# A change to a kernel

A Trainium2 kernel in Tile for eight cores. Each change is traced through the code before it is run; then its result is given, and at the end why.

## The inputs

From the reference program:

~~~python
D_MODEL = 1024
BATCH = 1
SEQ = 1024
DEPTH = 2
CHUNK = 64
HEAD_DIM = 64
A_HEADS = 8
A_KV_HEADS = 2
A_GROUP = A_HEADS // A_KV_HEADS
A_WINDOW = 128
A_LEFT_CHUNKS = A_WINDOW // CHUNK - 1
ROPE_THETA = 500000.0
ROT_DIM = HEAD_DIM // 4
B_HEADS = 8
B_LEFT_CHUNKS = 8
MAX_REL = 128
N_REL = 2 * MAX_REL + 1
A_Q = A_HEADS * HEAD_DIM
A_KV = A_KV_HEADS * HEAD_DIM
B_W = B_HEADS * HEAD_DIM
QKV_WIDTH = A_Q + 2 * A_KV + 3 * B_W
MIX_WIDTH = A_Q + B_W
QKV_SPLITS = (A_Q, A_Q + A_KV, A_Q + 2 * A_KV, A_Q + 2 * A_KV + B_W, A_Q + 2 * A_KV + 2 * B_W)
D_FF = 2816
CONV_W = 3
PLE_DIM = 256
EPS = 1e-6
NEG_INF = -1e30
kernel_name = "hybrid_swa_sink_chunk_relpos_convffn_ple"
_drawn_inputs = setup_float32
def setup_float32(seed: int = 0) -> dict:
    key = jax.random.key(0)
    ks = jax.random.split(key, 20)
    f32 = jnp.float32
    nrm = lambda k, shape, scale: jax.random.normal(k, shape, f32) * scale
    gain = lambda k, shape: 1.0 + 0.02 * jax.random.normal(k, shape, f32)
    return {
        "x": nrm(ks[0], (BATCH, SEQ, D_MODEL), 1.0),
        "p": nrm(ks[1], (DEPTH, BATCH, SEQ, PLE_DIM), 1.0),
        "attn_norm": gain(ks[2], (DEPTH, D_MODEL)),
        "w_qkv": nrm(ks[3], (DEPTH, D_MODEL, QKV_WIDTH), D_MODEL ** -0.5),
        "a_q_norm": gain(ks[4], (DEPTH, HEAD_DIM)),
        "a_k_norm": gain(ks[5], (DEPTH, HEAD_DIM)),
        "a_sinks": nrm(ks[6], (DEPTH, A_HEADS), 0.5),
        "b_q_norm": gain(ks[7], (DEPTH, HEAD_DIM)),
        "b_k_norm": gain(ks[8], (DEPTH, HEAD_DIM)),
        "b_rel_bias": nrm(ks[9], (DEPTH, N_REL, B_HEADS), 0.5),
        "w_o": nrm(ks[10], (DEPTH, MIX_WIDTH, D_MODEL), MIX_WIDTH ** -0.5),
        "ffn_norm": gain(ks[11], (DEPTH, D_MODEL)),
        "w_up": nrm(ks[12], (DEPTH, D_MODEL, 2 * D_FF), D_MODEL ** -0.5),
        "conv_w": nrm(ks[13], (DEPTH, CONV_W, 2 * D_FF), CONV_W ** -0.5),
        "conv_b": nrm(ks[14], (DEPTH, 2 * D_FF), 0.02),
        "w_down": nrm(ks[15], (DEPTH, D_FF, D_MODEL), D_FF ** -0.5),
        "ple_norm": gain(ks[16], (DEPTH, D_MODEL)),
        "w_ple_gate": nrm(ks[17], (DEPTH, D_MODEL, D_MODEL), D_MODEL ** -0.5),
        "w_ple_proj": nrm(ks[18], (DEPTH, PLE_DIM, D_MODEL), PLE_DIM ** -0.5),
    }
def setup_float32(seed=0):
    import zlib
    import numpy as np
    out = dict(_drawn_inputs(seed))
    spreads = {}
    factors = {'attn_norm': 8.0,
     'a_q_norm': 8.0,
     'a_k_norm': 8.0,
     'a_sinks': 8.0,
     'b_q_norm': 8.0,
     'b_k_norm': 8.0,
     'ffn_norm': 3.129,
     'conv_b': 3.12,
     'ple_norm': 47.288}
    for name, (base, spread) in spreads.items():
        noise = np.random.default_rng([zlib.crc32(name.encode()), seed]).standard_normal(out[name].shape)
        drawn = base * np.exp(spread * noise) if base else spread * noise
        out[name] = __import__('jax').numpy.asarray(drawn.astype(out[name].dtype))
    for name, factor in factors.items():
        out[name] = (out[name] * factor).astype(out[name].dtype)
    return out
def setup_inputs():
    return {k: jnp.asarray(v).astype(jnp.bfloat16) for k, v in setup_float32(0).items()}
~~~

## The kernel

This version passes the check below. Parts that the changes do not touch are left out, as marked.

~~~python
import numpy as np
import concourse.bass as bass
from concourse import mybir
from concourse.masks import make_identity
BF = mybir.dt.bfloat16
F16 = mybir.dt.float16
F32 = mybir.dt.float32
ALU = mybir.AluOpType
ACTF = mybir.ActivationFunctionType
AX = mybir.AxisListType
EIGHT = ("core_a", "core_b", "hbm")
GROUPS = [list(range(8))]
D = 1024
S = 1024
NT = 8
FF = 2816
FC = 352
QW = 2304
EPS = 1e-6
NEG = -1e30
PIECES = tuple((256 * i, 256) for i in range(4))
HOFF = (0, 768, 512, 1280, 640, 1792)
def input_shard_spec():
    return {
        "p": (None, None, EIGHT, None),
        "a_sinks": (None, EIGHT),
        "b_rel_bias": (None, None, EIGHT),
        "w_down": (None, EIGHT, None),
    }
def rope_tables():
    half = 8
    inv = (500000.0 ** (-np.arange(half, dtype=np.float32) * np.float32(2.0 / 16))).astype(np.float32)
    ang = np.arange(S, dtype=np.float32)[:, None] * inv[None, :]
    c = np.cos(ang.astype(np.float64)).astype(np.float32)
    s = np.sin(ang.astype(np.float64)).astype(np.float32)
    t = np.concatenate([c, c, -s, s], axis=1)
    return np.ascontiguousarray(t.reshape(NT, 128, 32).transpose(1, 0, 2).reshape(128, NT * 32))
def kernel(tc, ins, outs):
    nc = tc.nc
    out = outs[0]
    x, p = ins["x"], ins["p"]
    w_qkv, w_o, w_up, w_down = ins["w_qkv"], ins["w_o"], ins["w_up"], ins["w_down"]
    w_gate, w_proj = ins["w_ple_gate"], ins["w_ple_proj"]
    pid = nc.sync.partition_id()
    kvh = pid // 4
    rope_dram = nc.inline_tensor(rope_tables(), name="rope_tab")
    from contextlib import ExitStack
    es = ExitStack()
    with es:
        cst = es.enter_context(tc.sbuf_pool(name="cst", bufs=1))
        wp = es.enter_context(tc.sbuf_pool(name="wp", bufs=1))
        big = es.enter_context(tc.sbuf_pool(name="big", bufs=1))
        wk = es.enter_context(tc.sbuf_pool(name="wk", bufs=2))
        dr = es.enter_context(tc.tile_pool(name="dr", bufs=1, space=bass.MemoryType.DRAM))
        def load(o, i, eng=None):
            return (eng or nc.sync).dma_start(out=o, in_=i)
        wqkv = [None, None]
        def load_wqkv(l):
            t = wp.tile([128, 8, 384], BF, name="wqkv", tag="wqkv")
            for j, off in enumerate(HOFF):
                o = off + (kvh if j in (2, 4) else pid) * 64
                load(t[:, :, j * 64:(j + 1) * 64],
                     w_qkv[l, :, bass.ds(o, 64)].rearrange("(k p) c -> p k c", p=128))
            wqkv[l] = t
        xown = cst.tile([128, D], BF, name="xown")
        load(xown[:], x[0, bass.ds(pid * 128, 128), :])
        vrow = cst.tile([52, 128], BF, name="vrow")
        vload = lambda j, nm: load(vrow[16 * j:16 * j + 16, :], ins[nm].rearrange("l (k p) -> (l k) p", p=128))
        vload(0, "attn_norm")
        load_wqkv(0)
        warm = cst.tile([128, 1], F32, name="warm")
        nc.vector.memset(warm[:], 0.0)
        nc.scalar.activation(warm[:], warm[:], ACTF.Exp)
        ident = cst.tile([128, 128], BF, name="ident")
        make_identity(nc, ident[:])
        identh = cst.tile([128, 128], F16, name="identh")
        nc.vector.tensor_copy(out=identh[:], in_=ident[:])
        identf = cst.tile([128, 128], F32, name="identf")
        nc.vector.tensor_copy(out=identf[:], in_=ident[:])
        mhalf = cst.tile([128, 8], F32, name="mhalf")
        nc.vector.memset(mhalf[:], -0.5)
        maskA = cst.tile([128, 256], F32, name="maskA")
# ... lines 83 to 86 left out
        gT = cst.tile([128, 52], F32, name="gT")
        sA = []
        for j in range(2):
            sA.append(cst.tile([128, 257], F32, name="sA%d" % j))
        crow = cst.tile([16, FC], BF, name="crow")
        cwT = cst.tile([128, 3, 16], F32, name="cwT")
        weights = {}
        def load_wo(l):
            t = wp.tile([128, 8, D], BF, name="wo", tag="wo")
            for j in range(2):
                load(t[64 * j:64 * j + 64, :, :], w_o[l, 512 * j:512 * j + 512, :].rearrange("(r q) d -> q r d", q=64))
            weights["wo", l] = t
        def load_up(l):
            t = wp.tile([128, 8, 2, FC], BF, name="wup", tag="wup")
            for j in range(2):
                load(t[:, :, j, :], w_up[l, :, bass.ds(pid * FC + j * FF, FC)].rearrange("(k p) c -> p k c", p=128))
            weights["up", l] = t
        def load_down(l):
            t = wp.tile([128, 3, D], BF, name="wdn", tag="wdn")
            load(t[:, 0:2, :], w_down[l, 0:256, :].rearrange("(i q) d -> q i d", q=128))
            load(t[0:96, 2, :], w_down[l, 256:352, :])
            weights["dn", l] = t
        def load_gate(l):
            t = wp.tile([128, 8, D], BF, name="wg", tag="wg")
            for j in range(2):
                load(t[:, 4 * j:4 * j + 4, :], w_gate[l, 512 * j:512 * j + 512, :].rearrange("(k q) d -> q k d", q=128))
            weights["gate", l] = t
        def load_proj(l):
            t = wp.tile([128, 2, D], BF, name="wpj", tag="wpj")
            load(t[:], w_proj[l].rearrange("(k q) d -> q k d", q=128))
            weights["proj", l] = t
            pr = wk.tile([128, 256], BF, name="prow")
            load(pr[:], p[l, 0, :, :])
            weights["p", l] = pr
        h = cst.tile([128, D], F32, name="h")
        def rstd_from(ss_ap, n):
            r = wk.tile([128, 8], F32, name="rstd")
            nc.gpsimd.tensor_tensor(r[:, 0:n], ss_ap, mhalf[:, 0:n], op=ALU.pow)
            return r
        def gather_x():
            xT = wk.tile([128, 8, 128], BF, name="xTo", tag="hT")
            jk = wk.tile([128, D], BF, name="jkx", tag="hn", bufs=1)
            ssx = wk.tile([128, 1], F32, name="ssx", bufs=1)
            nc.scalar.activation(jk[:], xown[:], ACTF.Square, accum_out=ssx[:])
            with tc.psum_pool(name="psx", bufs=1, reuse_waits="tile") as ps:
                for j in range(2):
                    tp = ps.tile([128, 4, 128], BF, name="tpx", tag="tp", bufs=2)
# ... lines 134 to 136 left out
                tpv = ps.tile([128, 16], BF, name="tpv")
# ... lines 138 to 140 left out
            with tc.psum_pool(name="psw", bufs=1, reuse_waits="tile") as ps:
                filler(ps, "w", 1, 9)
            hnT = [big.tile([128, 8, 2, 128], BF, name="ag", tag="ag%d" % c) for c in range(4)]
            with tc.collective(replica_groups=GROUPS, shared_outs=[d[:] for d in hnT] + [sall[:]], sems=5) as cc:
                incs = [cc.remote_dma_broadcast_einops(hnT[c][:], xT[:, 2 * c:2 * c + 2, :], remote_sem=cc.sems[c],
                                                       repeat="R p k t -> S p R k t") for c in range(4)]
                incs.append(cc.remote_dma_broadcast_einops(sall[:], ssx[:], remote_sem=cc.sems[4], repeat="R p f -> S p (R f)"))
                for c in range(4):
                    cc.wait_inc(cc.sems[c], incs[c], acquire=[hnT[c][:]])
                cc.wait_inc(cc.sems[4], incs[4], acquire=[sall[:]])
            whl = big.tile([128, 8, 640], BF, name="whl", tag="psend")
            wv = whl[:, :, 512:640].bitcast(F16)
# ... lines 153 to 160 left out
            prep.extend((whl, wv))
            return hnT
        prep = []
        grow = cst.tile([128, 2, 2, 32], F32, name="grow")
        ropeg = cst.tile([128, 2, NT, 2, 32], F32, name="ropeg")
        nsink = cst.tile([128, 2], F32, name="nsink")
        biasB = [cst.tile([128, 640], F32, name="biasB%d" % l) for l in range(2)]
        scr0 = big.tile([128, 2 * S + 1280], F16, name="scr0", tag="precv")
        hk = [scr0[:, 2 * S + 640 * l:2 * S + 640 * l + 640].bitcast(BF) for l in range(2)]
        sall = cst.tile([128, 8], F32, name="sall")
        def filler(ps, tag, bufs, n):
            if n:
                f = ps.tile([128, 512], F32, name="fill", tag=tag, bufs=bufs)
                for i in range(n):
                    nc.tensor.matmul(f[:], identh[:], fsrc[:], start=True, stop=True)
        fsrc = cst.tile([128, 512], F16, name="fsrc")
        nc.gpsimd.memset(fsrc[:], 0.5)
        rx = cst.tile([128, 8], F32, name="rx")
        ex = cst.tile([128, 8], F32, name="ex")
        gA = cst.tile([128, 8], F32, name="gA")
        def attention(l, hnT, after_setup=None):
            L0 = l == 0
            nh = 2 if L0 else 1
            QT = F32 if L0 else F16
            ysend = big.tile([128, 8, 128], F16, name="ysend", tag="ysend")
            yrecv = big.tile([128, 8, 128], F16, name="yrecv", tag="yrecv")
            with tc.psum_pool(name="psa%d" % l, bufs=1, reuse_waits="tile") as ps, \
                    tc.sbuf_pool(name="pa%d" % l, bufs=2, reuse_waits="tile") as pa, \
                    tc.manual_schedule(engines={mybir.EngineType.PE, mybir.EngineType.Activation,
                                                mybir.EngineType.DVE, mybir.EngineType.Pool}):
                vsb = pa.tile([128, 8, 128], F16, name="vsb", bufs=1)
                if L0:
                    kk = scr0[:, 0:2 * S].rearrange("p (c s) -> p c s", c=2)
                else:
                    kk = big.tile([128, nh, S], F16, name="kk", tag="precv")
# ... lines 196 to 203 left out
                def qkv(j, mid=None):
                    mm = ps.tile([128, 2, 512], F32, name="mm", tag="w", bufs=2)
                    for u in range(2):
                        t = 2 * j + u
                        if u and mid is not None:
                            tqk(mid)
                        hx = lambda k: hnT[k // 2][:, t, k % 2, :]
                        if L0:
                            for k in range(8):
# ... lines 213 to 227 left out
                    sq = pa.tile([128, 2, 256], F32, name="sq", bufs=2)
                    nc.scalar.activation(sq[:], mm[:, :, 0:256], ACTF.Square)
                    qraw = pa.tile([128, 2, 256], F32, name="qraw", bufs=2)
# ... lines 231 to 234 left out
                    s8 = pa.tile([128, 2, 4], F32, name="s8")
                    nc.vector.tensor_reduce(out=s8[:], in_=sq[:].rearrange("p t (h d) -> p t h d", h=4), op=ALU.add, axis=AX.X)
                    s8b = pa.tile([128, 2, 4], F32, name="s8b")
                    nc.vector.tensor_tensor(s8b[:], s8[:], ex[:, 2 * j:2 * j + 2].unsqueeze(2).broadcast_to([128, 2, 4]), op=ALU.add)
                    r8 = pa.tile([128, 8], F32, name="r8")
                    nc.gpsimd.tensor_tensor(r8[:], s8b[:].rearrange("p t h -> p (t h)"), mhalf[:], op=ALU.pow)
                    raw[j] = (qraw, r8)
                def norm(j):
                    qraw, r8 = raw.pop(j)
                    qn = pa.tile([128, 2, 4, 64], QT, name="qn")
# ... lines 245 to 247 left out
                    t1 = pa.tile([128, 2, 2, 16], F32, name="t1")
                    t2 = pa.tile([128, 2, 2, 16], F32, name="t2")
                    rp = lambda c0, c1: rt[:, 2 * j:2 * j + 2, :, c0:c1]
                    eng = nc.gpsimd if j == 3 else nc.vector
                    eng.tensor_tensor(t1[:], qa, rp(0, 16), op=ALU.mult)
# ... lines 253 to 256 left out
                def tqk(j):
                    qn = tqs.pop(j)
                    tq = ps.tile([128, 2, 2, 128], QT, name="tq", tag=("pt0", "pt1", "y", "y")[j], bufs=1)
# ... lines 260 to 262 left out
                    qt = pa.tile([128, nh, 2, 128], F16, name="qt", bufs=4)
                    kc = lambda c: kk[:, c, 256 * j:256 * j + 256].rearrange("p (u t) -> p u t", u=2)
                    gq, gk = gT[:, 48 + 2 * l:49 + 2 * l], gT[:, 49 + 2 * l:50 + 2 * l]
                    nc.scalar.activation(kc(0), tq[:, 1, :, :], ACTF.Copy, scale=gk)
# ... lines 267 to 273 left out
                def geom(t):
                    nb, na = min(t + 1, 5), min(t + 1, 2)
                    return nb, (t + 1 - nb) * 128, nb * 128, na, (t + 1 - na) * 128, 256 - na * 128
                terms = [(0, 0), (1, 0), (0, 1)] if L0 else [(0, 0)]
                nt = len(terms)
                def scoresB(t, withA):
                    qt = qts[t // 2][:, :, t % 2, :]
                    nb, k0, kw, na, ka0, a0 = geom(t)
                    sp = ps.tile([128, 1024], F32, name="sp", tag="w", bufs=2)
                    sa = ps.tile([128, 256], F32, name="sa", tag="tq", bufs=1) if withA else None
                    for i, (u, v) in enumerate([(0, min(kw, 512))] + ([(512, kw)] if kw > 512 else [])):
                        for c, (qc, kc) in enumerate(terms):
                            nc.tensor.matmul(sp[:, u:v], qt[64:128, qc, :], kk[64:128, kc, k0 + u:k0 + v], start=(c == 0), stop=(c == nt - 1))
                            if withA and i == 0:
                                nc.tensor.matmul(sa[:, a0:256], qt[0:64, qc, :], kk[0:64, kc, ka0:ka0 + na * 128], start=(c == 0), stop=(c == nt - 1))
                    sm[t] = (sp, sa) if withA else sp
                def scoresA(t):
                    qt = qts[t // 2][:, :, t % 2, :]
                    nb, k0, kw, na, ka0, a0 = geom(t)
                    sa = ps.tile([128, 256], F32, name="sa", tag="tq", bufs=1)
                    for c, (qc, kc) in enumerate(terms):
                        nc.tensor.matmul(sa[:, a0:256], qt[0:64, qc, :], kk[0:64, kc, ka0:ka0 + na * 128], start=(c == 0), stop=(c == nt - 1))
                    sm[t] = (sm[t], sa)
                def softmax(t):
# ... lines 298 to 302 left out
                    negm = pa.tile([128, 2], F32, name="negm")
                    z = pa.tile([128, 2], F32, name="z", bufs=3)
                    sBs = pa.tile([128, 640], F32, name="sBs")
# ... lines 306 to 310 left out
                    pB = pa.tile([128, 640], F16, name="pB", bufs=3)
                    pA = pa.tile([128, 257], F16, name="pA", bufs=3)
# ... lines 313 to 315 left out
                def diag(t):
                    pB, pA, z = sm[t]
                    dg = pa.tile([128, 2, 128], F16, name="dg", bufs=3)
                    rz = pa.tile([128, 2], F32, name="rz")
                    nc.vector.reciprocal(rz[:], z[:])
                    nc.gpsimd.tensor_tensor(dg[:], identh[:].unsqueeze(1).broadcast_to([128, 2, 128]),
                                            rz[:].unsqueeze(2).broadcast_to([128, 2, 128]), op=ALU.mult)
                    sm[t] = (pB, pA, dg)
                def pt_t(t):
                    nb, k0, kw, na, ka0, a0 = geom(t)
                    pB, pA, dg = sm[t]
                    pts = pa.tile([128, 7, 128], F16, name="pts", bufs=3)
# ... lines 328 to 330 left out
                    for i, (lo, hi) in enumerate(((0, hb), (hb, nb + na))):
                        pt = ps.tile([128, 4, 128], F32, name="pt%d" % i, tag="pt%d" % i, bufs=1)
# ... lines 333 to 340 left out
                def pv(t):
                    nb, k0, kw, na, ka0, a0 = geom(t)
                    pts = sm.pop(t)
                    y = ps.tile([128, 128], F32, name="y", tag="y", bufs=1)
                    for b in range(na):
                        nc.tensor.matmul(y[0:64, :], vsb[:, t + 1 - na + b, 0:64], pts[:, nb + b, :], start=(b == 0), stop=(b == na - 1))
                    for b in range(nb):
                        nc.tensor.matmul(y[64:128, :], vsb[:, t + 1 - nb + b, 64:128], pts[:, b, :], start=(b == 0), stop=(b == nb - 1))
                    nc.scalar.copy(ysend[:, t, :], y[:])
# ... lines 350 to 367 left out
                for it in range(8):
# ... lines 369 to 374 left out
                    if it == 4:
                        tqk(3)
                        filler(ps, "pt1", 1, 4)
                    if not withA:
                        scoresA(it)
                    softmax(it)
                    if it == 0:
                        if not L0:
                            norm(2)
                        filler(ps, "pt1", 1, 5)
                    if it == 1:
                        if not L0:
                            norm(3)
                        tqk(2)
                        filler(ps, "pt1", 1, 5)
                    if it == 2:
                        if L0:
                            norm(3)
                        filler(ps, "y", 1, 4)
                diag(7)
                with tc.collective(replica_groups=GROUPS, shared_outs=[yrecv[:]], sems=1) as cc:
                    pt_t(6)
                    pv(5)
                    pt_t(7)
                    pv(6)
                    pv(7)
                    inc = cc.remote_dma_broadcast_einops(yrecv[:], ysend[:], remote_sem=cc.sems[0], rearrange="R p S t -> S p R t")
                    fold(False, weights["up", l].rearrange("p k j c -> p k (j c)"), 16 + 8 * l)
                    filler(ps, "w", 2, 8)
                    if after_setup is not None:
                        after_setup(ps)
                    cc.wait_inc(cc.sems[0], inc, acquire=[yrecv[:]])
            return yrecv
        def conv_params(ps):
            for i in range(3):
                w = min(128, FC - i * 128)
                tpc = ps.tile([128, 16], BF, name="tpc", tag="tq", bufs=1)
                nc.tensor.transpose(tpc[0:w, :], crow[:, i * 128:i * 128 + w], ident[0:16, 0:16])
                nc.vector.tensor_scalar_mul(out=cwT[0:w, i, 0:16:2], in0=tpc[0:w, 0:16:2], scalar1=0.5)
                nc.vector.tensor_copy(out=cwT[0:w, i, 1:16:2], in_=tpc[0:w, 1:16:2])
        def fold(eng_act, w3, gcol):
            for k in range(8):
                if eng_act:
                    nc.scalar.activation(w3[:, k, :].bitcast(F16), w3[:, k, :], ACTF.Copy, scale=gT[:, gcol + k:gcol + k + 1])
                else:
                    nc.vector.tensor_scalar_mul(out=w3[:, k, :].bitcast(F16), in0=w3[:, k, :], scalar1=gT[:, gcol + k:gcol + k + 1])
        sf = cst.tile([128, 1], F32, name="sf")
        isf = cst.tile([128, 1], F32, name="isf")
        def token1(l, yrecv):
            wo = weights["wo", l]
            ss = wk.tile([128, 4], F32, name="ss4")
            hT = wk.tile([128, 8, 128], F16, name="hT", tag="hT")
            res = [big.tile([128, 8, 2, 128], F16, name="ag", tag="ag%d" % c) for c in range(4)]
            pr, wpj = weights["p", l], weights["proj", l]
            pj = big.tile([128, D], F32, name="pj", tag="pj")
            with tc.psum_pool(name="pso%d" % l, bufs=1, reuse_waits="tile") as ps, \
                    tc.manual_schedule(engines={mybir.EngineType.PE, mybir.EngineType.Activation,
                                                mybir.EngineType.DVE, mybir.EngineType.Pool}), \
                    tc.collective(replica_groups=GROUPS, shared_outs=[d[:] for d in res], sems=4) as cc:
                for i, (c0, n) in enumerate(PIECES):
                    sl = slice(c0, c0 + n)
                    o = ps.tile([128, 512], F32, name="o", tag="o", bufs=3)
# ... lines 437 to 439 left out
                    jk = wk.tile([128, 512], BF, name="jk")
                    nc.scalar.activation(jk[:, 0:n], h[:, sl], ACTF.Square, accum_out=ss[:, i:i + 1])
                s0 = wk.tile([128, 1], F32, name="s0")
                nc.vector.tensor_reduce(out=s0[:], in_=ss[:, 0:3], op=ALU.add, axis=AX.X)
                s1 = wk.tile([128, 1], F32, name="s1")
                nc.vector.tensor_scalar(out=s1[:], in0=s0[:], scalar1=ss[:, 3:4], scalar2=float(D * EPS), op0=ALU.add, op1=ALU.add)
                r = rstd_from(s1[:], 1)
                hn = wk.tile([128, D], F16, name="hn", tag="hn", bufs=1)
                tps = [ps.tile([128, 4, 128], F16, name="tp", tag="tp%d" % (q // 2), bufs=1) if q % 2 == 0 else None for q in range(4)]
                filler(ps, "fill", 1, 10)
                incs = []
                for q in range(4):
                    sl = slice(256 * q, 256 * q + 256)
# ... lines 453 to 456 left out
                for q in range(4):
# ... lines 458 to 461 left out
                    eng(hT[:, 2 * q:2 * q + 2, :], tp[:, 2 * (q % 2):2 * (q % 2) + 2, :])
                    incs.append(cc.remote_dma_broadcast_einops(res[q][:], hT[:, 2 * q:2 * q + 2, :], remote_sem=cc.sems[q],
                                                               repeat="R p k t -> S p R k t"))
                tpp = ps.tile([128, 2, 128], BF, name="tpp", tag="tp0")
                for k in range(2):
                    nc.tensor.transpose(tpp[:, k, :], pr[:, k * 128:(k + 1) * 128], ident[:])
                pT = wk.tile([128, 2, 128], BF, name="pT")
                nc.vector.tensor_copy(out=pT[:], in_=tpp[:])
                nc.vector.tensor_scalar_mul(out=sf[:], in0=r[:, 0:1], scalar1=32.0)
                s2 = wk.tile([128, 1], F32, name="s2")
                nc.vector.tensor_scalar_mul(out=s2[:], in0=r[:, 0:1], scalar1=64.0)
                nc.vector.reciprocal(isf[:], s2[:])
                for j in range(2):
                    sl = slice(512 * j, 512 * j + 512)
                    o = ps.tile([128, 512], F32, name="o", tag="o", bufs=3)
                    for k in range(2):
                        nc.tensor.matmul(o[:], pT[:, k, :], wpj[:, k, sl], start=(k == 0), stop=(k == 1))
                    nc.scalar.mul(pj[:, sl], o[:], 0.5)
                filler(ps, "fill", 1, 5)
                fold(False, weights["gate", l], 32 + 8 * l)
                if l == 0:
                    fold(True, wqkv[1], 8)
                for q in range(4):
                    cc.wait_inc(cc.sems[q], incs[q], acquire=[res[q][:]])
            return res, pj
        def ffn(l, hnT):
            wup, wdn = weights["up", l], weights["dn", l]
            with tc.psum_pool(name="psf%d" % l, bufs=1, reuse_waits="tile") as ps, \
                    tc.sbuf_pool(name="pf%d" % l, bufs=2, reuse_waits="tile") as pf, \
                    tc.manual_schedule(engines={mybir.EngineType.PE, mybir.EngineType.Activation,
                                                mybir.EngineType.DVE, mybir.EngineType.Pool}):
                act = pf.tile([128, 3, S], F16, name="act", bufs=1)
                u16 = []
                for i in range(6):
                    ut = pf.tile([128, 2 + S], F16, name="u16_%d" % i, bufs=1)
                    nc.gpsimd.memset(ut[:, 0:2], 0.0)
                    u16.append(ut)
                order = [(i, part) for i in range(3) for part in range(2)]
                wid = [128, 128, 96]
                hcs = {}
                def mms(i, part, hf, pt, k):
                    w = wid[i]
                    nc.tensor.matmul(pt[0:w, :], wup[:, k, part, i * 128:i * 128 + w].bitcast(F16),
                                     hnT[k // 2][:, 4 * hf:4 * hf + 4, k % 2, :], start=(k == 0), stop=(k == 7))
                def post(i, part, hf, pt):
                    w = wid[i]
                    u = u16[2 * i + part]
                    lo = 512 * hf
                    c = lambda tap: cwT[0:w, i, l * 6 + tap * 2 + part:l * 6 + tap * 2 + part + 1]
                    b = cwT[0:w, i, 12 + l * 2 + part:13 + l * 2 + part]
                    nc.scalar.copy(u[0:w, 2 + lo:2 + lo + 512], pt[0:w, :])
                    h0 = pf.tile([128, 512], F32, name="hc0", bufs=2)
                    nc.scalar.activation(h0[0:w, :], pt[0:w, :], ACTF.Identity, bias=b, scale=c(2))
                    h1 = pf.tile([128, 512], F32, name="hc1", bufs=2)
                    nc.vector.scalar_tensor_tensor(h1[0:w, :], u[0:w, 1 + lo:513 + lo], c(1), h0[0:w, :], op0=ALU.mult, op1=ALU.add)
                    h2 = pf.tile([128, 512], F32 if part else F16, name="hc2_%d" % part, bufs=3)
                    nc.vector.scalar_tensor_tensor(h2[0:w, :], u[0:w, lo:512 + lo], c(0), h1[0:w, :], op0=ALU.mult, op1=ALU.add)
                    hcs[i, part, hf] = h2
                def glu(i, hf):
                    w = wid[i]
                    lo = 512 * hf
                    a2, g2 = hcs.pop((i, 0, hf)), hcs.pop((i, 1, hf))
                    th = pf.tile([128, 512], F32, name="th")
                    nc.scalar.activation(th[0:w, :], g2[0:w, :], ACTF.Tanh, scale=0.5)
                    sg = pf.tile([128, 512], F16, name="sg")
                    nc.vector.scalar_tensor_tensor(sg[0:w, :], th[0:w, :], 1.0, g2[0:w, :], op0=ALU.add, op1=ALU.mult)
                    nc.gpsimd.tensor_tensor(act[0:w, i, lo:lo + 512], sg[0:w, :], a2[0:w, :], op=ALU.mult)
                snd = big.tile([128, 4, 8, 256], F16, name="psend", tag="psend")
                def down(t, d0, nd):
                    pt = ps.tile([128, 512], F32, name="u", tag="u", bufs=8)
                    n = 256 * nd
                    for i in range(3):
                        w = wid[i]
                        nc.tensor.matmul(pt[:, 0:n], act[0:w, i, t * 128:(t + 1) * 128], wdn[0:w, i, 256 * d0:256 * d0 + n], start=(i == 0), stop=(i == 2))
                    dst, src = snd[:, d0:d0 + nd, t, :], pt[:, 0:n].rearrange("p (d f) -> p d f", d=nd)
                    if (t + d0 // 2) % 2 == 0:
                        nc.scalar.copy(dst, src)
                    else:
                        nc.vector.tensor_copy(out=dst, in_=src)
                seq = [(*key, 0) for key in order] + [(*key, 1) for key in order]
                first = seq[:3]
                pts = {key: ps.tile([128, 512], F32, name="u", tag="u", bufs=8) for key in first}
                for k in range(8):
                    for key in first:
                        mms(*key, pts[key], k)
                pend = []
                for key in seq:
                    (i, part, hf) = key
                    if key in pts:
                        pt = pts[key]
                    else:
                        pt = ps.tile([128, 512], F32, name="u", tag="u", bufs=8)
                        for k in range(8):
                            mms(i, part, hf, pt, k)
                    post(i, part, hf, pt)
                    if part == 0 and pend:
                        glu(*pend.pop())
                    if part == 1:
                        pend.append((i, hf))
                recv = big.tile([128, 4, 8, 256], F16, name="precv", tag="precv")
                with tc.collective(replica_groups=GROUPS, shared_outs=[recv[:]], sems=4) as cc:
                    for t in range(2):
                        for dh in range(2):
                            down(t, 2 * dh, 2)
                    glu(*pend.pop())
                    for t in range(2, 4):
                        for dh in range(2):
                            down(t, 2 * dh, 2)
                    incs = []
                    for dh in range(4):
                        for t in range(4, 8):
                            down(t, dh, 1)
                        incs.append(cc.remote_dma_broadcast_einops(recv[:, dh], snd[:, dh], remote_sem=cc.sems[dh],
                                                                   rearrange="R p S f -> S p R f"))
                    for dh in range(4):
                        cc.wait_inc(cc.sems[dh], incs[dh], acquire=[recv[:, dh]])
            return recv
        def token2(l, recv, pj):
            wg = weights["gate", l]
            ss = wk.tile([128, 4], F32, name="ss4")
            ss4 = wk.tile([128, 4], F32, name="ss4b")
            hT = wk.tile([128, 8, 128], F16, name="hT", tag="hT")
            hT2 = wk.tile([128, 8, 128], F16, name="hT", tag="hT")
            if l == 0:
                res = [big.tile([128, 8, 2, 128], F16, name="ag", tag="ag%d" % c) for c in range(4)]
                mv = wk.tile([128, 1], F32, name="mv")
            else:
                oall = big.tile([128, 4, 8, 256], BF, name="oall", tag="psend")
                res = [oall[:, c] for c in range(4)]
                obs = [big.tile([128, 256], BF, name="ob", tag="ob%d" % c) for c in range(4)]
            with tc.psum_pool(name="psg%d" % l, bufs=1, reuse_waits="tile") as ps, \
                    tc.manual_schedule(engines={mybir.EngineType.PE, mybir.EngineType.Activation,
                                                mybir.EngineType.DVE, mybir.EngineType.Pool}), ExitStack() as cst_:
                cc = cst_.enter_context(tc.collective(replica_groups=GROUPS, shared_outs=([d[:] for d in res] + [sall[:]]) if l == 0 else [oall[:]],
                                                      sems=5 - l))
                filler(ps, "o", 2, 5)
                gs = [ps.tile([128, 256], F32, name="g", tag="g%d" % q, bufs=1) for q in range(4)]
                hss = {}
                def red(i):
                    c0, n = PIECES[i]
                    sl = slice(c0, c0 + n)
                    o = ps.tile([128, 512], F32, name="o", tag="o", bufs=2)
                    for r in range(8):
                        nc.tensor.matmul(o[:, 0:n], identh[:], recv[:, i, r, :], start=(r == 0), stop=(r == 7))
                    nc.vector.tensor_tensor(h[:, sl], o[:, 0:n], h[:, sl], op=ALU.add)
                    hs = wk.tile([128, 256], F16, name="hs", bufs=4)
                    nc.vector.tensor_scalar_mul(out=hs[:], in0=h[:, sl], scalar1=sf[:, 0:1])
                    hss[i] = hs
                def sqr(i):
                    c0, n = PIECES[i]
                    jk = wk.tile([128, 512], BF, name="jk")
                    nc.scalar.activation(jk[:, 0:n], h[:, c0:c0 + n], ACTF.Square, accum_out=ss[:, i:i + 1])
                def trp(i):
                    c0, n = PIECES[i]
                    hs = hss[i]
                    tp = ps.tile([128, 4, 128], F16, name="tp", tag="tp", bufs=2)
                    for k in range(n // 128):
                        nc.tensor.transpose(tp[:, k, :], hs[:, k * 128:k * 128 + 128], identh[:])
                    nc.scalar.copy(hT[:, c0 // 128:(c0 + n) // 128, :], tp[:, 0:n // 128, :])
                def gate(ks, q):
                    for k in ks:
                        nc.tensor.matmul(gs[q][:], hT[:, k, :], wg[:, k, 256 * q:256 * q + 256].bitcast(F16), start=(k == 0), stop=(k == 7))
                red(0)
                red(1)
                trp(0)
                sqr(0)
                red(2)
                trp(1)
                sqr(1)
                for q in range(4):
                    gate(range(0, 2), q)
                red(3)
                trp(2)
                sqr(2)
                for q in range(4):
                    gate(range(2, 4), q)
                trp(3)
                sqr(3)
                s0 = wk.tile([128, 1], F32, name="s0")
                nc.vector.tensor_reduce(out=s0[:], in_=ss[:, 0:3], op=ALU.add, axis=AX.X)
                s1 = wk.tile([128, 1], F32, name="s1")
                nc.vector.tensor_scalar(out=s1[:], in0=s0[:], scalar1=ss[:, 3:4], scalar2=float(D * EPS), op0=ALU.add, op1=ALU.add)
                r = rstd_from(s1[:], 1)
                fac = wk.tile([128, 1], F32, name="fac")
                nc.vector.tensor_tensor(fac[:], r[:, 0:1], isf[:], op=ALU.mult)
                if l == 0:
                    sn = wk.tile([128, 1], F32, name="sn")
                    nc.vector.tensor_scalar_mul(out=sn[:], in0=r[:, 0:1], scalar1=32.0)
                    sn2 = wk.tile([128, 1], F32, name="sn2")
                    nc.vector.tensor_tensor(sn2[:], sn[:], sn[:], op=ALU.mult)
                for q in range(4):
                    gate(range(4, 8), q)
                filler(ps, "o", 2, 5 if l == 0 else 0)
                incs = []
                ths = []
                for q in range(4):
                    th = wk.tile([128, 256], F32, name="thg", bufs=4)
                    nc.scalar.activation(th[:], gs[q][:], ACTF.Tanh, scale=fac[:, 0:1])
                    ths.append(th)
                for q in range(4):
                    sl = slice(256 * q, 256 * q + 256)
                    pg = wk.tile([128, 256], F32, name="pg")
                    nc.vector.scalar_tensor_tensor(pg[:], ths[q][:], 1.0, pj[:, sl], op0=ALU.add, op1=ALU.mult)
                    if l == 0:
                        nc.vector.tensor_tensor(h[:, sl], h[:, sl], pg[:], op=ALU.add)
                        hs = wk.tile([128, 256], F16, name="hs", bufs=4)
                        nc.vector.tensor_scalar_mul(out=hs[:], in0=h[:, sl], scalar1=sn[:, 0:1])
                        tp = ps.tile([128, 4, 128], F16, name="tp", tag="tp", bufs=2)
                        for k in range(2):
                            nc.tensor.transpose(tp[:, k, :], hs[:, k * 128:k * 128 + 128], identh[:])
                        nc.scalar.copy(hT2[:, 2 * q:2 * q + 2, :], tp[:, 0:2, :])
                        filler(ps, "o", 2, 3)
                        jk = wk.tile([128, 512], BF, name="jk")
                        nc.scalar.activation(jk[:, 0:256], h[:, sl], ACTF.Square, accum_out=ss4[:, q:q + 1])
                        incs.append(cc.remote_dma_broadcast_einops(res[q][:], hT2[:, 2 * q:2 * q + 2, :], remote_sem=cc.sems[q],
                                                                   repeat="R p k t -> S p R k t"))
                    else:
                        nc.vector.tensor_tensor(obs[q][:], h[:, sl], pg[:], op=ALU.add)
                        incs.append(cc.remote_dma_broadcast_einops(res[q], obs[q][:], remote_sem=cc.sems[q], repeat="R p f -> S p R f"))
                if l == 0:
                    sh = wk.tile([128, 1], F32, name="sh")
                    nc.vector.tensor_reduce(out=sh[:], in_=ss4[:], op=ALU.add, axis=AX.X)
                    nc.vector.scalar_tensor_tensor(mv[:], sh[:], float(D * EPS), sn2[:], op0=ALU.add, op1=ALU.mult)
                    incs.append(cc.remote_dma_broadcast_einops(sall[:], mv[:], remote_sem=cc.sems[4], repeat="R p f -> S p (R f)"))
                    filler(ps, "o", 2, 8)
                for q in range(4):
                    cc.wait_inc(cc.sems[q], incs[q], acquire=[res[q][:] if l == 0 else res[q]])
                if l == 0:
                    cc.wait_inc(cc.sems[4], incs[4], acquire=[sall[:]])
            if l == 0:
                return res
            for q in range(4):
                load(out[0].rearrange("(r q) d -> q r d", q=128)[:, :, 256 * q:256 * q + 256], res[q])
        def load_rest(l, hnT):
            for c in range(4):
                last = load(gdram[4 * l + c:4 * l + c + 1, :], hnT[c][0:1, 0, 0, 0:8].bitcast(BF) if l else hnT[c][0:1, 0, 0, 0:8])
            with tc.issue_after(last.ins):
                load_wo(l)
                if l == 0:
                    load(crow[0:12, :], ins["conv_w"].rearrange("l t (q c) -> (l t q) c", q=2)[:, bass.ds(pid * FC, FC)])
                    load(crow[12:16, :], ins["conv_b"].rearrange("l (q c) -> (l q) c", q=2)[:, bass.ds(pid * FC, FC)])
                load_up(l)
                load_down(l)
                load_proj(l)
                load_gate(l)
        gdram = dr.tile([8, 8], BF, name="gdram")
        hnT = gather_x()
        vrow2 = cst.tile([36, 128], BF, name="vrow2")
        for j, c in enumerate("qk"):
            for i, ab in enumerate("ab"):
                load(vrow2[32 + j:35 + j:2, 64 * i:64 * i + 64], ins["%s_%s_norm" % (ab, c)][:, :])
        for j, nm in enumerate(("ffn_norm", "ple_norm")):
            load(vrow2[16 * j:16 * j + 16, :], ins[nm].rearrange("l (k p) -> (l k) p", p=128))
        rope = cst.tile([128, NT, 32], F32, name="rope")
        load(rope[:], rope_dram[:, :].rearrange("p (t c) -> p t c", t=NT))
        graw = cst.tile([128, 2, 2, 16], BF, name="graw")
        for j, c in enumerate("qk"):
            load(graw[:, :, j, :], ins["a_%s_norm" % c][:, 0:16].unsqueeze(0).broadcast_to([128, 2, 16]))
        sink = cst.tile([128, 2], BF, name="sink")
        load(sink[:], ins["a_sinks"].rearrange("l h -> h l").broadcast_to([128, 2]))
        erow = cst.tile([1, 2, 768], BF, name="erow")
        trow = cst.tile([1, 2, 257], BF, name="trow")
        load(trow[:], ins["b_rel_bias"].rearrange("l r h -> h l r"))
        edram = dr.tile([2, 768], BF, name="edram")
        def consts1(ps):
            nc.vector.tensor_copy(out=erow[:, :, 0:256], in_=trow[:, :, 1:257])
            nc.vector.tensor_copy(out=erow[:, :, 256:768], in_=trow[:, :, 256:257].broadcast_to([1, 2, 512]))
            load(edram[:].rearrange("l m -> (l m)").unsqueeze(0), erow[:].rearrange("o l m -> o (l m)"))
            for l in range(2):
                e = edram[:]
                load(hk[l], bass.AP(e.tensor, e.offset + l * 768, [[1, 128], [1, 640]]))
            msx = cst.tile([128, 8], F32, name="msx")
            nc.vector.tensor_scalar(out=msx[:], in0=sall[:], scalar1=1.0 / D, scalar2=EPS, op0=ALU.mult, op1=ALU.add)
            nc.gpsimd.tensor_tensor(rx[:], msx[:], mhalf[:], op=ALU.pow)
            nc.vector.tensor_scalar_mul(out=ex[:], in0=msx[:], scalar1=64.0 * EPS)
            for j, m in enumerate((1.0, 8.0)):
                for (d0, d1, s0) in ((0, 16, 0), (16, 24, 8), (24, 32, 0)):
                    nc.vector.tensor_scalar_mul(out=grow[:, :, j, d0:d1], in0=graw[:, :, j, s0:s0 + d1 - d0], scalar1=m)
            for l in range(2):
                for j in range(2):
                    nc.vector.tensor_tensor(ropeg[:, l, :, j, :], rope[:], grow[:, l, j, :].unsqueeze(1).broadcast_to([128, NT, 32]), op=ALU.mult)
        def consts2(ps):
            nc.vector.tensor_scalar_mul(out=nsink[:], in0=sink[:], scalar1=-1.0)
            for j in range(2):
                nc.gpsimd.tensor_copy(out=sA[j][:, 256:257], in_=nsink[:, 0:1])
            tpv = ps.tile([128, 36], BF, name="tpv2", tag="y", bufs=1)
            nc.tensor.transpose(tpv[:], vrow2[:], ident[0:36, 0:36])
            nc.vector.tensor_scalar_mul(out=gT[:, 16:48], in0=tpv[:, 0:32], scalar1=32.0)
            nc.vector.tensor_copy(out=gT[:, 48:52:2], in_=tpv[:, 32:36:2])
            nc.vector.tensor_scalar_mul(out=gT[:, 49:52:2], in0=tpv[:, 33:36:2], scalar1=8.0)
            nc.vector.memset(gT[0:16, 48:52], 1.0)
        def consts3():
            for l in range(2):
                bb = biasB[l]
                hap = hk[l]
                rev = bass.AP(hap.tensor, hap.offset + 639, [list(hap.ap[0]), [-1, 640]])
                nc.vector.tensor_copy(out=bb[:], in_=rev)
                nc.vector.memset(bb[64:128, 0:64], NEG)
                nc.vector.memset(bb[0:64, 576:640], NEG)
        for l in range(2):
            load_rest(l, hnT)
            yrecv = attention(l, hnT, conv_params if l == 0 else None)
            if l == 0:
                load_wqkv(1)
            hnTf, pj = token1(l, yrecv)
            recv = ffn(l, hnTf)
            hnT = token2(l, recv, pj)
~~~

## The check

Each version is built for the chip and then run in the instruction-level simulator with its race detector on. The run must end, and the outputs must be finite and agree with the reference within bounds. A version can fail by a data race, a semaphore race, a deadlock, NaN or inf, wrong values, a read of memory that it has not written, or a refusal by the build. The simulator fills memory that was never written with NaN and refuses most reads of bytes that still belong to an earlier tile. Tile gives a tile its slot at its first write; tiles of one tag take their slots in the order in which the code first writes them, while other ready work may be reordered; a deadlock over slots is found when the kernel is built.

## Change 1, to the kernel above

~~~diff
--- before.py
+++ after.py
@@ -2,6 +2,7 @@
 import concourse.bass as bass
 from concourse import mybir
 from concourse.masks import make_identity
+from concourse.libnrt import get_dma_mask_from_physical, logical_to_physical_core_id, CoreAddress
 BF = mybir.dt.bfloat16
 F16 = mybir.dt.float16
 F32 = mybir.dt.float32
@@ -576,6 +577,19 @@
                     for dh in range(4):
                         cc.wait_inc(cc.sems[dh], incs[dh], acquire=[recv[:, dh]])
             return recv
+        def gather_to_rank0(cc, srcs, dsts):
+            for arm in tc.SwitchCoreId([mybir.EngineType.Pool], n=128):
+                rank = arm.logical % 8
+                route = lambda r: (logical_to_physical_core_id(arm.logical - rank + r, 0))
+                root = route(0)
+                to = CoreAddress.from_physical(root)
+                mask = get_dma_mask_from_physical(arm.pa.phys, root)
+                for q in range(4):
+                    cc.remote_dma(dsts[q][:, rank, :], srcs[q][:], remote_sem=cc.sems[q], pid=to.pnc, routing_id=to.rid, dma_engine_mask=mask)
+                if rank == 0:
+                    total = sum(get_dma_mask_from_physical(route(r), root).bit_count() for r in range(8))
+                    for q in range(4):
+                        cc.wait_inc(cc.sems[q], total, acquire=[dsts[q]])
         def token2(l, recv, pj):
             wg = weights["gate", l]
             ss = wk.tile([128, 4], F32, name="ss4")
@@ -670,24 +684,26 @@
                         for k in range(2):
                             nc.tensor.transpose(tp[:, k, :], hs[:, k * 128:k * 128 + 128], identh[:])
                         nc.scalar.copy(hT2[:, 2 * q:2 * q + 2, :], tp[:, 0:2, :])
-                        filler(ps, "o", 2, 3)
+                        if q == 0:
+                            filler(ps, "o", 2, 3)
                         jk = wk.tile([128, 512], BF, name="jk")
                         nc.scalar.activation(jk[:, 0:256], h[:, sl], ACTF.Square, accum_out=ss4[:, q:q + 1])
                         incs.append(cc.remote_dma_broadcast_einops(res[q][:], hT2[:, 2 * q:2 * q + 2, :], remote_sem=cc.sems[q],
                                                                    repeat="R p k t -> S p R k t"))
                     else:
                         nc.vector.tensor_tensor(obs[q][:], h[:, sl], pg[:], op=ALU.add)
-                        incs.append(cc.remote_dma_broadcast_einops(res[q], obs[q][:], remote_sem=cc.sems[q], repeat="R p f -> S p R f"))
                 if l == 0:
                     sh = wk.tile([128, 1], F32, name="sh")
                     nc.vector.tensor_reduce(out=sh[:], in_=ss4[:], op=ALU.add, axis=AX.X)
                     nc.vector.scalar_tensor_tensor(mv[:], sh[:], float(D * EPS), sn2[:], op0=ALU.add, op1=ALU.mult)
                     incs.append(cc.remote_dma_broadcast_einops(sall[:], mv[:], remote_sem=cc.sems[4], repeat="R p f -> S p (R f)"))
-                    filler(ps, "o", 2, 8)
-                for q in range(4):
-                    cc.wait_inc(cc.sems[q], incs[q], acquire=[res[q][:] if l == 0 else res[q]])
+                    filler(ps, "o", 2, 4)
                 if l == 0:
+                    for q in range(4):
+                        cc.wait_inc(cc.sems[q], incs[q], acquire=[res[q][:]])
                     cc.wait_inc(cc.sems[4], incs[4], acquire=[sall[:]])
+                else:
+                    gather_to_rank0(cc, obs, res)
             if l == 0:
                 return res
             for q in range(4):
~~~

### Trace

1. The diff, hunk by hunk.
 - Import hunk: adds `get_dma_mask_from_physical`, `logical_to_physical_core_id`, `CoreAddress`. No buffers.
 - New `gather_to_rank0(cc, srcs, dsts)`: a Pool-only `SwitchCoreId` with `n=128`. Each arm issues four `remote_dma` from `srcs[q]` to `dsts[q][:, rank, :]`, using `cc.sems[0..3]`. Only `rank == 0` arms hold `wait_inc`.
 - `token2`, l == 0: the per-q filler (tag "o") runs only for q == 0.
 - `token2`, l == 1: the broadcast of `obs[q]` to every rank is removed.
 - `token2`, l == 0: the final filler goes from 8 matmuls to 4.
 - Waits: the l == 0 waits for `sems[0..3]` move under the `if`; l == 1 calls `gather_to_rank0(cc, obs, res)`.

2. Fillers. Does anything read a filler tile, or depend on one? `filler` allocates `f` with `tag=tag, bufs=bufs` and writes it with `start=True, stop=True`; no line reads `f`. In l == 0 the "o" sequence was: the first filler, four `red` tiles, a filler of 5, four fillers of 3, a filler of 8. It becomes: first, four, one of 5, one of 3, one of 4. Each is one [128, 512] F32 tile, 2048 bytes per partition, one bank. Banks: "o" 2, `g0..g3` 4, "tp" 2, total 8 as before. Removing these unread tiles removes no value that any line reads. The transposes into `tp` keep their own operands `hs` and `identh`. This closes.

3. l == 0 waits. `incs` receives four entries for q = 0..3 and a fifth for `sall`, so `incs[0..4]` match `sems[0..4]`, with `sems=5 - l` = 5. The waits acquire `res[q][:]` and then `sall[:]`, in the order used before. Layer 0 is unchanged in effect.

4. l == 1 operand shapes. `oall` is [128, 4, 8, 256] BF, `res[c] = oall[:, c]` is [128, 8, 256], so `dsts[q][:, rank, :]` is [128, 256] with rank 0..7. `obs[q]` is [128, 256] BF. Source and destination agree in shape and dtype. Both are SBUF, which DMA may touch. `obs[q]` is written in full by `tensor_tensor(obs[q][:], h[:, sl], pg[:])` before the call. The source side closes. `oall` takes 4*8*256*2 = 16384 bytes in tag "psend", the same as `snd`; no growth.

5. Routes and counts. For logical 0: rank 0, `route(r)` maps 0 + r, root is `route(0)`. For logical 5: rank 5, base 0, root `route(0)`, and the write lands in `oall[:, q, 5, :]` of the root. For logical 127: rank 7, base 120, root `route(0)` = the physical id of 120. So each group of eight sends to its own rank 0. The rank 0 core also sends to itself, filling index 0. Together ranks 0..7 fill all eight R positions of the root's four pieces.
 The root waits for `total`, the sum of the mask bit counts over r = 0..7, and each sender uses the mask for its own pair. Does each selected engine add one? The Trainium skill's DMA page says participating engines finish independently and each posts a strongly ordered increment after its data. It does not describe this remote call. If the increment is one per masked engine, sender counts and `total` agree by construction, and each q has its own semaphore.

6. Where do the other ranks get `oall`? The removed line was `remote_dma_broadcast_einops(res[q], obs[q][:], ..., repeat="R p f -> S p R f")`, whose S axis delivered every sender R to every destination S. After the change, `to` is always the root. For rank 5, the four DMAs write `oall` at rank 0; none writes `oall` on rank 5. No other line of `token2` writes `oall` or `res` for l == 1.

7. Do the other ranks read it? After the collective, outside any switch and any test on `pid`, stand the lines:
 `for q in range(4): load(out[0].rearrange("(r q) d -> q r d", q=128)[:, :, 256 * q:256 * q + 256], res[q])`.
 `if l == 0: return res` skips them only for layer 0. So rank 5 issues four Sync DMAs that each read `oall[:, q]`: 128 partitions, 8 * 256 elements, 4096 bytes per partition, 16384 in all. Rank 0's reads follow its acquire, with all eight senders counted. Rank 5's reads follow no arrival, since its arm holds no `wait_inc`.

8. What do those bytes hold on rank 5? Tag "psend" lives in `big` with `bufs=1`. Its tiles in order are `whl`, layer 0's `snd`, layer 1's `snd`, then `oall`. `snd` of layer 1 was filled in F16 by `down`. `oall` takes the same slot. Nothing writes the new tile on rank 5, so the store reads bytes last written for `snd`. Could `shared_outs=[oall[:]]` count as a write? It names memory that peers may fill; on rank 5 no peer fills it and no `wait_inc` acquires it there. The acquire in the root's arm is executed only on the root. The check refuses most reads of bytes that still belong to an earlier tile, so this condition is likely met on ranks 1 to 7 for q = 0. No schedule avoids it, because no write exists.

9. Could the result escape because only rank 0's output matters? The printed lines have every core store the whole of `out`; how the check selects outputs is not printed. Even so, the stale read itself precedes any comparison. If stale reads were tolerated there, the stores of ranks 1 to 7 would hold F16 bit patterns taken as BF, which are wrong values unless those outputs are ignored.

10. Remaining places. Could a non-root core hang? Its arm holds no `wait_inc`, and its sends need its peers' readiness, which the collective arranges by means not printed. Could the root hang? Only if `total` differs from the increments, which step 5 found consistent. Issuing on Pool does not break the DMA memory rules. A sender that leaves early is not seen to rewrite `obs`, as no later line uses it.

11. Weighing. The filler cuts and layer 0 waits close. The root's gather closes as far as the printed code shows. The fault met first, certain on every schedule, is the unconditional store of `res[q]` on ranks 1 to 7 from `oall`, a tile with no writer there and a slot last owned by `snd`. Wrong values rank second, as the consequence if the read is let through. A pass would require those ranks' reads and outputs to be ignored. The forecast is a read of memory not written for its tile.

Verdict before the run: it reads memory that it has not written, or goes out of bounds (chance of passing: 27 in 100).

### Result

The version read memory that it had not written, or went out of bounds.

~~~text
concourse.bass_interp.WorkerFailure: Worker process crashed during simulation: 6 (exit code 1), 8 (exit code 1)
Worker 6 raised RuntimeError: Attempt to read data for sbuf tensor oall_2851 (id: 459) accessed memory that's potentially conflicting with
- psend_2490 (line 530, id: 407)
(The other workers' errors are in this exception's `raised`, and on stderr.)
~~~

## Trying a fix

Steps 6 to 8 found this. Worker 6 read `oall_2851` (id 459) while its bytes still belonged to `psend_2490` (line 530, id 407), layer 1's `snd`. Worker 8 also crashed, with its error not printed. Only rank 0 receives the gather, so only rank 0 may store.

~~~diff
--- before.py
+++ after.py
@@ -707,6 +707,8 @@
             if l == 0:
                 return res
-            for q in range(4):
-                load(out[0].rearrange("(r q) d -> q r d", q=128)[:, :, 256 * q:256 * q + 256], res[q])
+            for arm in tc.SwitchCoreId([mybir.EngineType.Pool], n=128):
+                if arm.logical % 8 == 0:
+                    for q in range(4):
+                        load(out[0].rearrange("(r q) d -> q r d", q=128)[:, :, 256 * q:256 * q + 256], res[q], nc.gpsimd)
         def load_rest(l, hnT):
             for c in range(4):
~~~

The four stores run only on the gathering core, after the collective, where each read waits for the largest announced count. Ranks 1 to 7 then never read `oall`. The main risk is that their `out` stays unwritten, which fails if the check compares every core's output. A second risk is a Pool DMA inside a switch, or a count fault that the first crash hid. No space is added, so passing is somewhat likelier than not. Chance of passing: 60 in 100.

The patched version passed the check.

The run confirms that ranks 1 to 7 need not store `out` for this check, and that Pool DMAs in a switch are accepted; the patched version was not run on a chip. The patch cures the fault and keeps the gather. It gives up issuing the last stores from Sync, and adds a second switch. The `if rank == 0` arm of `gather_to_rank0` is another place for the stores. The filler cuts were not tested alone.

## Why change 1 failed

The case turns on a rule of the check: most reads of bytes that still belong to an earlier tile are refused, and these stores' reads of `oall` are among them. Before the change the broadcast's S axis filled `oall` on every core, and each core's wait ordered its store after those arrivals. Here a `wait_inc` declares a count, and the join pads the other arms up to it; neither brings data to a rank that no core sends to.

On a chip ranks 1 to 7 would store stale F16 bytes as BF into `out`. Whether that harms depends on whether `out` is shared or read from those cores, which is not printed.

The trace in hindsight. The forecast was right, by the right cause. Steps 6 to 8 decided it. Steps 7 and 8 need a correction in a detail. Step 7 says that rank 5's reads follow no arrival "since its arm holds no `wait_inc`"; the reads stand after the join, so they wait for the padded count, and no data arrives because no core sends to rank 5. Step 8 says "The acquire in the root's arm is executed only on the root"; here `wait_inc` executes nothing, it declares a count, and the join pads the other arms up to the root's total. The finding stands, since a padded count brings no bytes. Step 9's open doubt is settled for the simulator: the patched version stores from rank 0 alone and passes, so the other ranks' stores were not needed. Its second fault, wrong values from those stores, is absent there. Step 5's assumed increments are supported by that pass. How worker numbers map to ranks is not printed.

To carry over. When a broadcast to all cores becomes a gather to one, check every later read of the destination tile that a core which no longer receives still executes: on such a core, if nothing else has written that tile there, the slot still holds an earlier tile's bytes, or bytes never written.
